# A change to a kernel

A Trainium2 kernel in raw Bass. Each change is traced through the code before it is run; then its result is given, and at the end why.

## The inputs

From the reference program:

~~~python
D_MODEL = 1024
BATCH = 1
SEQ = 256
DEPTH = 2
N_A_LAYERS = max(1, DEPTH // 2)
N_B_LAYERS = DEPTH - N_A_LAYERS
DIFF_HEADS = 8
DIFF_QK_DIM = 64
DIFF_V_DIM = 2 * DIFF_QK_DIM
T5_BUCKETS = 32
T5_MAX_DISTANCE = 128
MLA_HEADS = 16
MLA_QK_NOPE = 128
MLA_QK_ROPE = 64
MLA_V_DIM = 128
MLA_Q_LORA = 512
MLA_KV_LORA = 256
ROPE_BASE = 10000.0
D_FF = 2816
CONV_WIDTH = 3
PLE_DIM = 256
Q_BLOCK = 128
RMS_EPS = 1e-6
NEG_INF = -1e30
POS_OFFSET_MAX = 1024
GRID_W = 64
CTX_LEN = 256
N_MIXERS = 2
HEAD_DIM = 64
NORM_EPS = 1e-6
ATTN_SCALE = HEAD_DIM ** -0.5
A_HEADS = 16
A_KV_HEADS = 4
A_GROUP = A_HEADS // A_KV_HEADS
A_WIDTH = A_HEADS * HEAD_DIM
A_KV_WIDTH = A_KV_HEADS * HEAD_DIM
A_IN = 2 * A_WIDTH + 2 * A_KV_WIDTH
ROPE_THETA = 10000.0
ROPE_AXIS_DIM = HEAD_DIM // 2
ROPE_HALF = ROPE_AXIS_DIM // 2
B_HEADS = 16
B_WIDTH = B_HEADS * HEAD_DIM
B_IN = 4 * B_WIDTH
WIN_R = 8
WIN_C = 16
N_A_LAYERS_2 = (DEPTH + N_MIXERS - 1) // N_MIXERS
N_B_LAYERS_2 = DEPTH // N_MIXERS
def setup_inputs(seed=0):
    out = dict(first_inputs(seed))
    for name, value in second_inputs(seed + 1).items():
        if name != "x":
            out[name + "_2"] = value
    return out
def setup_inputs(seed=0):
    import zlib
    import numpy as np
    out = dict(_drawn_inputs(seed))
    spreads = {}
    factors = {'a_lam_k1': 8.0,
     'a_lam_q2': 8.0,
     'kv_norm': 4.726,
     'ckv_norm': 4.801,
     'k_nope_norm': 8.0,
     'k_pe_norm': 8.0,
     'b_cq_norm': 8.0,
     'b_q_nope_norm': 8.0,
     'b_q_pe_norm': 8.0,
     'ffn_conv_b': 3.682,
     'ple_norm': 6.194,
     'ctx_2': 4.431,
     'norm_g_2': 8.0,
     'b_mod_2': 8.0,
     'a_q_norm_g_2': 8.0,
     'a_k_norm_g_2': 8.0,
     'b_rpb_2': 64.0,
     'final_norm_g_2': 7.911}
    for name, (base, spread) in spreads.items():
        noise = np.random.default_rng([zlib.crc32(name.encode()), seed]).standard_normal(out[name].shape)
        drawn = base * np.exp(spread * noise) if base else spread * noise
        out[name] = __import__('jax').numpy.asarray(drawn.astype(out[name].dtype))
    for name, factor in factors.items():
        out[name] = (out[name] * factor).astype(out[name].dtype)
    return out
~~~

## The kernel

This version passes the check below. Parts that the changes do not touch are left out, as marked.

~~~python
import math
from contextlib import ExitStack
import numpy as np
import concourse.bass as bass
from concourse import mybir
F32 = mybir.dt.float32
F32R = mybir.dt.float32r
BF16 = mybir.dt.bfloat16
I32 = mybir.dt.int32
ACT = mybir.ActivationFunctionType
ALU = mybir.AluOpType
AX = mybir.AxisListType.X
# ... lines 13 to 16 left out
FF = 2816
FT = FF // P
# ... lines 19 to 26 left out
PLAIN = 16
CHUNKS = 8
GROUPS = 4
# ... lines 30 to 36 left out
START = {}
# ... lines 38 to 109 left out
def program(nc, x_tok, wst, wmod, vec, cst, x_t, ctx_t, p_t, pos, pos4, tab, rpb, lam4, grow, y_t):
    with ExitStack() as ctx:
        def sb(name, shape, dt=F32):
            return ctx.enter_context(nc.sbuf_tensor(name, shape, dt))
        def sem(name):
            return ctx.enter_context(nc.semaphore(name))
# ... lines 116 to 128 left out
        HSQ = sb("HSQ", [P, 2, 512])
        HRS = sb("HRS", [P, 2, 512])
# ... lines 131 to 134 left out
        HH = sb("HH", [P, 2, T], F32R)
        HL = sb("HL", [P, 2, T], F32R)
# ... lines 137 to 173 left out
        UB = ATT[:, :, :, :].rearrange("p a b c -> p (a b c)")
        U = [UB[:, 0:516].rearrange("p (a t) -> p a t", a=2), UB[:, 516:1032].rearrange("p (a t) -> p a t", a=2)]
        CB = [UB[:, 1032:1544].rearrange("p (a t) -> p a t", a=2), HSQ[:, 0, :].rearrange("p (a t) -> p a t", a=2)]
        SG = [HRS[:, 0, 0:T], HRS[:, 1, 0:T]]
        HID = [HRS[:, 0, T:2 * T], HRS[:, 1, T:2 * T]]
# ... lines 179 to 209 left out
        PRB = [ATP[:, :, :], RSQ[:, :, :], HSQ[:, :, :]]
# ... lines 211 to 226 left out
        def token_sum(b, n):
            return SM[:, 56 + 8 * (b % 2):56 + 8 * (b % 2) + n]
        def token_scale(b, n):
            return SM[:, 16 + 8 * (b % 2):16 + 8 * (b % 2) + n]
        def flat2(ap, i):
            return ap[:, 2 * i:2 * i + 2, :].rearrange("p n t -> p (n t)")
        def bc(ap, n):
            return ap.unsqueeze(1).broadcast_to([P, n, ap.shape[1]])
        G = [ctx.enter_context(nc.psum_tensor(f"G{i}", [P, 512], F32)) for i in range(2)]
        AA = ctx.enter_context(nc.psum_tensor("A", [P, 2048], F32))
        RO = ctx.enter_context(nc.psum_tensor("R", [P, 1024], F32))
        A = [AA[:, 512 * i:512 * i + 512] for i in range(4)]
        R, O = RO[:, 0:512], RO[:, 512:1024]
        ST = [R, O]
        w_raw = [sem(f"w_raw{i}") for i in range(RAWS)]
        w_hi, w_lo, w_used = sem("w_hi"), sem("w_lo"), sem("w_used")
        bank_free = [sem("bank_free0"), sem("bank_free1")]
        in_vec, in_cst, in_x, in_cx, in_tab, in_p, in_nb, in_lam = (
            sem("in_vec"), sem("in_cst"), sem("in_x"), sem("in_cx"), sem("in_tab"), sem("in_p"), sem("in_nb"),
            sem("in_lam"))
        x_hi, x_lo, x_full = sem("x_hi"), sem("x_lo"), sem("x_full")
        h_upd = sem("h_upd")
        tm_mm, tm_sq, tm_ss, tm_rt, tm_rc, tm_ap, tm_tr, tm_ev, tm_xl, tm_v, in_row = (
            sem("tm_mm"), sem("tm_sq"), sem("tm_ss"), sem("tm_rt"), sem("tm_rc"), sem("tm_ap"), sem("tm_tr"),
            sem("tm_ev"), sem("tm_xl"), sem("tm_v"), sem("in_row"))
        row_sq, row_mm, row_rt, row_ok = sem("row_sq"), sem("row_mm"), sem("row_rt"), sem("row_ok")
        row_tr, row_col = sem("row_tr"), sem("row_col")
        hn_sq, hn_ss, hn_rt, hn_rc, hn_ok, hn_tr = (sem("hn_sq"), sem("hn_ss"), sem("hn_rt"), sem("hn_rc"),
                                                    sem("hn_ok"), sem("hn_tr"))
        rp_mm, rp_a, rp_b, rp_ok = sem("rp_mm"), sem("rp_a"), sem("rp_b"), sem("rp_ok")
        at_s, at_b, at_mx, at_ex, at_rc, at_lm, at_pa, at_p, at_t, at_tc, at_pv, at_g, at_oh, at_o = (
            sem("at_s"), sem("at_b"), sem("at_mx"), sem("at_ex"), sem("at_rc"), sem("at_lm"), sem("at_pa"), sem("at_p"),
            sem("at_t"), sem("at_tc"), sem("at_pv"), sem("at_g"), sem("at_oh"), sem("at_o"))
# ... lines 260 to 266 stand in the diff
                                                      sem("t_near"), sem("t_far"))
        r_dve, r_sin = sem("r_dve"), sem("r_sin")
        l_dve, l_exp, l_ok = sem("l_dve"), sem("l_exp"), sem("l_ok")
        m_zero, m_sil, m_used, m_y, m_tr, m_ok = (sem("m_zero"), sem("m_sil"), sem("m_used"), sem("m_y"), sem("m_tr"),
                                                  sem("m_ok"))
        m_raw = [sem(f"m_raw{i}") for i in range(RMS)]
        sum_step = sem("sum_step")
        r_raw = [sem(f"r_raw{i}") for i in range(2)]
        r_vec = [sem(f"r_vec{i}") for i in range(2)]
        h_sq = sem("h_sq")
        mask_ok = sem("mask_ok")
        z_ok = sem("z_ok")
        fin_sq, out_g, out_p = sem("fin_sq"), sem("out_g"), sem("out_p")
        nb_ok, small_ok, out_t, y_out = sem("nb_ok"), sem("small_ok"), sem("out_t"), sem("y_out")
        ao_x = sem("ao_x")
        in_gain = sem("in_gain")
        in_x2, in_xt, x_sq = sem("in_x2"), sem("in_xt"), sem("x_sq")
        XS = {}
        n = 0
        for name, m in (("l0", 8), ("l0_o", 8), ("ffn0", 8), ("pg0", 8), ("l1", 16),
                        ("ffn1", 8), ("pg1", 8), ("ac", 8), ("a", 8), ("b", 8), ("bc", 8)):
            n += m
            XS[name] = n
        RSW = {}
        n = 0
        SUMMED = {"ffn0": RSQ, "pg0": RSQ, "l1": RSQ, "ac": ATP, "ffn1": RSQ, "pg1": RSQ, "a": RSQ}
        for name, k in (("l0", 0), ("ffn0", 1), ("pg0", 2), ("l1", 3), ("ac", 5), ("ffn1", 4), ("pg1", 6),
                        ("a", 7), ("b", 8), ("bc", 9), ("fin", 10)):
            m = 0 if k == 0 else 1 if name in SUMMED else 4
            RSW[name] = (n, m, k)
            n += m
        SQP = {"pg0": [RSQ[:, 0, :], RSQ[:, 1, :], HSQ[:, 1, :], RSQ[:, 1, :]]}
        for name in ("l1", "pg1", "a"):
# ... lines 300 to 311 left out
        def _(sp):
            def panel(p, slot, freed):
                if freed is not None:
                    sp.wait_ge(w_lo, freed)
# ... lines 316 to 330 left out
            with sp.Fori(1, turns) as i:
# ... lines 332 to 341 left out
        def _(pe):
# ... lines 343 to 356 left out
            def x_come(fresh, k, kt, per=1):
                if isinstance(fresh, list):
# ... lines 359 to 363 left out
            def gemm_unit(u, p, first, kt, x, ncol, width=T, xh=XH, xl=XL, fresh=None, per=1, out=None):
# ... lines 365 to 367 left out
                for c in range(ncol):
                    for k in range(kt):
# ... lines 370 to 375 left out
                        at = x[k] if isinstance(x, list) else x + k
# ... lines 377 to 382 left out
                        if i % PT == PT - 1:
                            m.then_inc(w_used, 1)
# ... lines 385 to 423 left out
            def token_unit(u, x, width, per, fresh=None, midway=None):
# ... lines 425 to 432 left out
                for k in range(kt):
# ... lines 434 to 443 left out
                    if k % per == per - 1 or k == kt - 1:
                        m.then_inc(w_used, 1)
# ... lines 446 to 484 left out
            def head_unit(tag, order, width, ready):
                kt = max(k for _, k in order) + 1
                done = 0
                for n, (c, k) in enumerate(order):
# ... lines 489 to 502 left out
                    if now > done:
                        m.then_inc(w_used, now - done)
# ... lines 505 to 509 left out
            def attention(s, scores, value, filler=0, behind=None, meanwhile=(0, 0), first=0, last=None, ready=()):
                units = attn_units(s)
                width = 1 if s == "l0" else 2
                for n in range(first, len(units) + 3 if last is None else last):
# ... lines 514 to 522 left out
                    def turn():
                        if 2 <= n <= len(units) + 1:
                            nk = units[n - 2][2]
                            a = AU0[s] + n - 2
                            for u, copied in ready:
                                if n - 2 == u:
                                    pe.wait_ge(tm_v, copied)
                            pe.wait_ge(at_p, a + 1)
                            if a >= 1:
                                pe.wait_ge(at_tc, a)
                            for c in range(width):
                                for k in range(nk):
                                    m = nc.tensor.transpose(ST[c][:, k * P:(k + 1) * P],
                                                            PRB[a % 3][:, c, k * P:(k + 1) * P], IDT)
                            m.then_inc(at_t, 1)
                    def values():
                        if n >= 3 and units[n - 3][4]:
                            p, qt, nk, job, last = units[n - 3]
# ... lines 541 to 545 left out
                    if s == "a":
                        turn()
                        values()
                    else:
                        values()
                        turn()
# ... lines 552 to 572 left out
            def first_unit(u, at4):
# ... lines 574 to 577 left out
                for k in range(KD):
# ... lines 579 to 588 left out
                    if k % 2:
                        m.then_inc(w_used, 1)
# ... lines 591 to 629 left out
                    m.then_inc(hn_tr, 1)
            pe.wait_ge(tm_ev, 8)
            pe.wait_ge(tm_v, 4)
            fill(12)
            pe.wait_ge(bias_ok, 1)
            attention("l0", scores_l0, value_l0, 5)
            fill(14)
            heads_turn(0)
            fill(6)
            heads_turn(1)
            fill(6)
            for u in range(4):
                gemm_unit(U0["l0_o"] + u, START["l0_o"] + 2 * u, 0, KD, 8, 2,
                          fresh=[XS["l0_o"] - 4] * 4 + [XS["l0_o"]] * 4 if u == 0 else None)
            turn_modulators(A[0], 1)
            def ffn(layer):
                tag = f"ffn{layer}"
                p0, u0 = START[tag], U0[tag]
                hb = FT * layer
                def hidden(par, pslot, bslot, free, p):
                    pe.wait_ge(bank_free[bslot], free)
                    for c in range(2):
                        take(p + c)
                        for k in range(KD):
                            wh, wl = wtile((pslot + c) % SPL, k)
                            m = mm3(G[bslot][:, c * T:(c + 1) * T], wh, wl, XH[:, k, :], XL[:, k, :],
                                    k == 0, k == KD - 1)
                        m.then_inc(w_used, 1)
                def down(par, pslot, ready, p, first, last):
                    take(p)
                    pe.wait_ge(f_h, ready)
                    for c in range(KD):
# ... lines 662 to 667 stand in the diff
                    for c in range(2):
                        take(p0 + c)
                        for k in ks:
                            x_come(XS[tag], k, KD)
                            wh, wl = wtile((p0 + c) % SPL, k)
                            m = mm3((A[3] if c else G[u0 % 2])[:, 0:T], wh, wl, XH[:, k, :], XL[:, k, :], k == 0, k == KD - 1)
                        if k == KD - 1:
                            m.then_inc(w_used, 1)
                row_stats(tag)
                hidden(1, p0 + 2, (u0 + 1) % 2, (u0 + 1) // 2, p0 + 2)
                def tile(j, i=0):
                    q = p0 + 4 + 3 * (j - 2)
                    hidden(j % 2, q, (u0 + j) % 2, i * 2 + (u0 + j) // 2, i * 12 + q)
                    down(j % 2, q + 2, i * 4 + (hb + j - 1), i * 12 + (q + 2), j == 2, False)
                if layer == 0:
                    pe.wait_ge(m_ok, 1)
                v0 = CHUNKS // 2 * layer
                def modulated(buf, turn, start=False, stop=False):
                    pe.wait_ge(r_vec[buf], turn + (v0 + 1))
                    pe.wait_ge(r_raw[buf], turn * 16 + 16 * (v0 + 1))
                    modulate(SV[:, buf, :], buf, start, stop)
                for j in range(2, 7):
                    tile(j)
                modulated(0, 0, start=True)
                with pe.Fori(0, 3) as i:
                    tile(7, i)
                    tile(8, i)
                    modulated(1, i)
                    tile(9, i)
                    tile(10, i)
                    modulated(0, i + 1)
                tile(19)
# ... lines 700 to 702 left out
                down(0, p0 + 64, hb + FT - 1, p0 + 64, False, False)
                down(1, p0 + 65, hb + FT, p0 + 65, False, True)
# ... lines 705 to 741 left out
            for u, (name, g, kt, panels) in enumerate(TOKEN):
                if u == len(TOKEN) - 1:
# ... lines 744 to 746 left out
                    attention("l1", scores_l1, value_l1, last=2)
# ... lines 748 to 779 left out
            def gemm_wide(tag, n, fresh=None, u0=0):
                for u in range(u0, n):
# ... lines 782 to 797 left out
            def wide_unit(u, fresh, at4, at6):
                name, g, end = WIDE[u]
                for k in range(KD):
# ... lines 801 to 810 left out
                    if k % 2:
                        m.then_inc(w_used, 1)
# ... lines 813 to 856 left out
            for u in gemm_wide("a_z", 8):
# ... lines 858 to 861 left out
                elif u == 6:
                    pe.wait_ge(tm_ev, TBLOCKS + 12)
                    pe.wait_ge(rp_ok, RP["a_k"] + 2)
                    attention("a", scores_a, value_a, last=2)
            first_o = head_unit("a_o", [(0, k) for k in range(KD)], 2 * T, lambda k: pe.wait_ge(at_o, 2 * k + 2))
            attention("a", scores_a, value_a, first=2, last=4)
# ... lines 868 to 884 left out
            for u in range(5, 8):
                part_o(u, bank(U0["a_o"] + u)[:, T:512], 8).then_inc(w_used, 1)
# ... lines 887 to 896 left out
            def value_unit(g, midway=None):
                for k in range(KD):
# ... lines 899 to 907 left out
                    if k % 2:
                        m.then_inc(w_used, 1)
# ... lines 910 to 925 left out
            def first_scores():
                pe.wait_ge(tm_v, TVALS + 8)
                attention("b", scores_b, value_b, last=2)
# ... lines 929 to 938 left out
            for c in range(2):
# ... lines 940 to 944 left out
                m.then_inc(w_used, 1)
# ... lines 946 to 949 left out
        def _(dv):
# ... lines 951 to 957 left out
            def split_lo(p, slot, raw):
                dv.wait_ge(w_hi, p + 1)
                v.tensor_tensor(WL[:, slot, :], RAW[:, raw, :], WH[:, slot, :].bitcast(F32),
                                ALU.subtract).then_inc(w_lo, 1)
            def ahead(p):
                while nxt[0] < min(p + SPL, NPAN):
                    split_lo(nxt[0], nxt[0] % SPL, nxt[0] % RAWS)
                    nxt[0] += 1
            def used(p):
                dv.wait_ge(w_used, p)
# ... lines 968 to 973 left out
            def x_rest(src, gain, xb, n, k0=0):
                for k in range(k0, n):
                    xn[0] += 1
                    dv.wait_ge(x_hi, xn[0])
                    at = xb[k] if isinstance(xb, list) else xb + k
                    v.scalar_tensor_tensor(XL[:, at, :], src[:, k, :], col(gain, k),
                                           XH[:, at, :].bitcast(F32), ALU.mult, ALU.subtract).then_inc(x_lo, 1)
            def two(u):
                return G[u % 2][:, :].rearrange("p (a t) -> p a t", a=2)
            def evac(u, end, dst, buf):
                used(end)
                v.tensor_tensor(dst, two(u), bc(RST[:, buf, :], 2), ALU.mult).then_inc(bank_free[u % 2], 1)
            def evac_plain(u, end, dst):
                used(end)
# ... lines 988 to 994 left out
            def scaled(s, n):
# ... lines 996 to 1002 left out
                if s == "l0":
                    p0, p1 = PRB[a % 3][:, 0, 0:nk * P], PRB[a % 3][:, 1, 0:nk * P]
                    v.tensor_scalar(p1, p1, rc[:, 1:2], LAM, ALU.mult, ALU.mult).then_inc(at_lm, 1)
                    dv.wait_ge(at_lm, a + 1)
                    v.scalar_tensor_tensor(p0, p0, rc[:, 0:1], p1, ALU.mult, ALU.add).then_inc(at_p, 1)
# ... lines 1008 to 1012 left out
            def attention(s, bias, take_out=None, first=0, last=None, done=0):
                units = attn_units(s)
                for n in range(first, len(units) + 4 if last is None else last):
# ... lines 1016 to 1047 left out
            link(v.tensor_tensor(TD, TAB3, PREV3, ALU.subtract))
            for i in range(3):
# ... lines 1050 to 1052 left out
                if i < 2:
                    link(v.tensor_tensor(TREST, TD, THI, ALU.subtract))
# ... lines 1055 to 1150 left out
            link(v.tensor_tensor(SM[:, 3:4], SM[:, 7:8], SM[:, 6:7], ALU.subtract))
            link(v.tensor_scalar(LAM, SM[:, 3:4], -LAM_INIT, None, ALU.add))
            link(v.tensor_scalar(SUBG, col("sub"), 1.0 - LAM_INIT, None, ALU.mult))
            v.memset(SM[:, 33:34], 0.0).then_inc(bias_ok, 1)
# ... lines 1155 to 1171 left out
            def heads_rest(g):
                for tt in range(2):
# ... lines 1174 to 1176 left out
                    v.scalar_tensor_tensor(XL[:, 8 + 4 * g:12 + 4 * g, t], A[2 * g + tt].rearrange("p (k t) -> p k t", k=4), SUBG,
                                           XH[:, 8 + 4 * g:12 + 4 * g, t].bitcast(F32), ALU.mult,
                                           ALU.subtract).then_inc(x_lo, 2)
# ... lines 1180 to 1204 left out
            def add_out(tag, per, gain, late):
                for u in range(4):
# ... lines 1207 to 1213 left out
                    used(e)
# ... lines 1215 to 1226 left out
            def modulated_rest(layer, r, ks):
                for k in ks:
                    xn[0] += 1
                    dv.wait_ge(x_hi, xn[0])
                    v.scalar_tensor_tensor(XL[:, 8 * r + k, :], XT[r][:, k, :], MD[:, layer, r, k:k + 1],
                                           XH[:, 8 * r + k, :].bitcast(F32), ALU.add, ALU.subtract).then_inc(x_lo, 1)
            def modulated(layer, r, src, ks):
                modulated_full(layer, r, src, ks)
                modulated_rest(layer, r, ks)
            def ffn(layer):
                tag = f"ffn{layer}"
                p0, u0, hb = START[tag], U0[tag], FT * layer
                for b in range(2):
                    v.memset(U[b][:, :, 0:2], 0.0).then_inc(f_zero, 1)
                dv.wait_ge(f_zero, 2 * layer + 2)
                def tile(b, bslot, j, p, n):
                    dv.wait_ge(w_used, p)
                    if isinstance(j, int) and j == 0:
                        v.tensor_tensor(U[b][:, 0, 2:2 + T], G[bslot][:, 0:T], RST[:, 0, :], ALU.mult)
                        v.tensor_tensor(U[b][:, 1, 2:2 + T], A[3][:, 0:T], RST[:, 0, :], ALU.mult).then_inc(bank_free[bslot], 1)
                        return
                    v.tensor_tensor(U[b][:, :, 2:2 + T], G[bslot][:, :].rearrange("p (a t) -> p a t", a=2),
                                    bc(RST[:, 0, :], 2), ALU.mult).then_inc(bank_free[bslot], 1)
                def conv(b, j, n):
                    dv.wait_ge(f_c, 2 * n + 2)
                    for a in range(2):
                        w1 = V[:, bass.ds(j + VC[f"cw1_{layer}"] + FT * a, 1)]
                        v.scalar_tensor_tensor(CB[b][:, a, :], U[b][:, a, 1:1 + T], w1, CB[b][:, a, :], ALU.mult,
                                               ALU.add).then_inc(f_s1, 1)
                    for a in (1, 0):
                        dv.wait_ge(f_s1, 2 * n + a + 1)
                        w0 = V[:, bass.ds(j + VC[f"cw0_{layer}"] + FT * a, 1)]
                        v.scalar_tensor_tensor(CB[b][:, a, :], U[b][:, a, 0:T], w0, CB[b][:, a, :], ALU.mult,
                                               ALU.add).then_inc(f_g if a else f_a, 1)
                row_factor(tag, 0)
                ahead(p0 + 2)
                for j in range(2):
# ... lines 1264 to 1274 stand in the diff
                    turn(j % 2, (u0 + j) % 2, j, p, p + 3, p + 3, hb + j)
                    if j == 5:
                        dv.wait_ge(p_hi, layer + 1)
                        v.tensor_tensor(XL[:, 8:10, :], PIN[:, layer, :, :], XH[:, 8:10, :].bitcast(F32),
                                        ALU.subtract).then_inc(p_lo, 1)
                    if layer == 1 and j == 2:
# ... lines 1281 to 1294 stand in the diff
                a, b = f"pp{layer}", f"pg{layer}"
                ahead(START[b] - 2)
                x_rest(H, f"ple{layer}", GATE[layer], KD)
                ahead(START[b] + 1)
                def added(u):
                    dv.wait_ge(p_sg, 4 * layer + u + 1)
                    evacuated(dv, U0[a] + u)
                    v.tensor_tensor(PG[:, u % 2, :], PG[:, u % 2, :], flat2(PJ, u), ALU.mult).then_inc(p_m, 1)
                    dv.wait_ge(p_m, 4 * layer + u + 1)
                    v.tensor_tensor(flat2(H, u), flat2(H, u), PG[:, u % 2, :], ALU.add).then_inc(h_upd, 1)
                def tiles(u):
                    if layer == 0:
                        x_rest(H, "attn1", 0, 2 * u + 2, 2 * u)
                    else:
                        modulated_rest(0, 1, range(2 * u, 2 * u + 2))
                for u in range(4):
                    e = START[b] + 2 * u + 2
                    if u == 0:
                        row_factor(b, 0)
# ... lines 1314 to 1323 stand in the diff
                if layer == 0:
                    ahead(e + 1)
            ffn(0)
            ple(0)
            x_rest(H, "kvn", 8, 4)
            ahead(START["l1_dq"] + 3)
            x_rest(H, "kvn", 8, KD, 4)
            def token_rest(u):
                at, n = (0, 4) if u == 0 else (4, 2)
                for tt in range(2):
                    b = TBLK[u] + tt
                    dv.wait_ge(tm_ev, b + 1)
                    v.tensor_tensor(XL[:, at:at + n, tt * P:(tt + 1) * P],
                                    A[2 + tt][:, 0:n * P].rearrange("p (k t) -> p k t", k=n),
                                    XH[:, at:at + n, tt * P:(tt + 1) * P].bitcast(F32), ALU.subtract).then_inc(tm_xl, 1)
            for u, (name, g, kt, panels) in enumerate(TOKEN):
                outs = [G[0][:, :], G[1][:, :]] if u % 2 else A[0:2]
                if u == 0:
                    ahead(START["l1_dq"] + 3)
                    dv.wait_ge(row_rt, RSW["l1"][2] + 1)
                    v.reciprocal(RCOL[:, :], RCOL[:, :]).then_inc(row_ok, 1)
                    dv.wait_ge(row_ok, RSW["l1"][2] + 1)
                    dv.wait_ge(in_row, 16)
                elif u == 1:
                    ahead(TEND[0] + 1)
                    token_rest(0)
                ahead(TEND[u] - 1)
                if u == len(TOKEN) - 1:
                    attention("l1", no_bias, None, 0, 2)
                    scaled("l1", 2)
                if name == "ukv":
                    if u < len(TOKEN) - 1:
# ... lines 1356 to 1396 left out
            def out_l1(un, o, j):
                dv.wait_ge(at_oh, un[0] + 1)
                v.tensor_tensor(flat2(XL, un[0]), o[:, :], flat2(XH, un[0]).bitcast(F32), ALU.subtract).then_inc(at_g, 1)
# ... lines 1400 to 1474 left out
            for u in range(5):
                e = START["a_o"] + u + 1
                ahead(e)
                used(e)
# ... lines 1479 to 1481 left out
            def late_c(u):
                used(START["a_o"] + u + 1)
# ... lines 1484 to 1499 left out
            for u in range(4):
                e = START["b_q"] + 2 * u + 2
                ahead(e)
                used(e)
# ... lines 1504 to 1529 left out
            for u in range(4):
                e = START["b_o"] + 2 * u + 2
                ahead(e)
                if u < 3:
                    used(e)
                g = G[(U0["b_o"] + u) % 2]
                for c in range(2):
                    t = 2 * u + c
                    if u == 3:
                        used(e - 1 + c)
# ... lines 1540 to 1547 left out
        def _(ac):
            act = nc.scalar.activation
            nxt = [0]
            def split_hi(p, slot, raw, landed):
                ac.wait_ge(w_raw[raw], landed)
                if not isinstance(p, int) or p >= SPL:
                    ac.wait_ge(w_used, p - SPL + 1)
                act(WH[:, slot, :], RAW[:, raw, :], ACT.Copy).then_inc(w_hi, 1)
            def ahead(p):
                while nxt[0] < min(p + SPL, NPAN):
                    n = nxt[0]
                    split_hi(n, n % SPL, n % RAWS, 16 * (n // RAWS + 1))
                    nxt[0] += 1
# ... lines 1561 to 1563 left out
            def x_high(src, gain, xb, n, ready, free=None, k0=0):
                if free is not None:
                    ac.wait_ge(w_used, free)
                for k in range(k0, n):
                    ready(k)
                    act(XH[:, xb[k] if isinstance(xb, list) else xb + k, :], src[:, k, :], ACT.Copy, scale=col(gain, k)).then_inc(x_hi, 1)
# ... lines 1570 to 1573 left out
            def attention(s, out=None, first=0, last=None):
                units = attn_units(s)
                width = 1 if s == "l0" else 2
                for n in range(first, len(units) + 4 if last is None else last):
                    if 2 <= n <= len(units) + 1:
                        p, qt, nk, job, last = units[n - 2]
# ... lines 1580 to 1649 left out
            for u, (name, g, end) in enumerate(FIRST):
# ... lines 1651 to 1663 left out
                for tt in range(2):
# ... lines 1665 to 1667 left out
                    else:
                        ac.wait_ge(w_used, end)
# ... lines 1670 to 1706 left out
                for u in range(4):
                    e = START[tag] + per * (u + 1)
                    ahead(e - 1)
                    if late and u == 3:
                        x_high(H, gain, 0, 6, after(tag), e - 1)
                    elif u and not late:
                        x_high(H, gain, 0, 2 * u, after(tag), None, 2 * u - 2)
                    ahead(e)
                x_high(H, gain, 0, KD, after(tag), e if late else None, 6)
            splits("l0_o", 2, "ffn0", False)
            def ffn(layer):
                tag = f"ffn{layer}"
                p0, u0, hb = START[tag], U0[tag], FT * layer
                ahead(p0 + 1)
                root(tag, 0, D)
                if layer == 1:
                    root("ac", 1, D, R[:, T:2 * T])
                ahead(p0 + 2)
                def conv(b, bslot, freed, j, n):
                    ac.wait_ge(bank_free[bslot], freed)
                    if not isinstance(n, int) or n >= 2:
                        ac.wait_ge(f_h, n - 1)
                    for a in range(2):
                        act(CB[b][:, a, :], U[b][:, a, 2:2 + T], ACT.Identity,
                            bias=V[:, bass.ds(j + VC[f"cb_{layer}"] + FT * a, 1)],
                            scale=V[:, bass.ds(j + VC[f"cw2_{layer}"] + FT * a, 1)]).then_inc(f_c, 1)
                def gate(b, n):
                    ac.wait_ge(f_g, n + 1)
                    act(SG[b], CB[b][:, 1, :], ACT.Silu).then_inc(f_sg, 1)
                ahead(p0 + 3)
                conv(0, u0 % 2, u0 // 2 + 1, 0, hb)
                gate(0, hb)
# ... lines 1739 to 1750 stand in the diff
                    p = p0 + 4 + 3 * (j - 2)
                    turn(j % 2, (u0 + j) % 2, (u0 + j) // 2 + 1, j, p, p + 3, lands(p), hb + j)
# ... lines 1753 to 1763 stand in the diff
                a, b = f"pp{layer}", f"pg{layer}"
                def projected(u):
                    g = U0[a] + u
                    ac.wait_ge(w_used, START[a] + u // 2 + 1)
                    act(flat2(PJ, u), G[g % 2][:, :] if u < 2 else A[u - 2], ACT.Copy).then_inc(bank_free[g % 2], 1)
                after_gate = "a" if layer else "l1"
                def squared(i, name=b):
                    if name == after_gate:
                        ac.wait_ge(h_upd, 8 * layer + 5 + i)
                        if i == 0:
                            ac.wait_ge(row_mm, RSW[name][0])
                    if i == 3:
                        ac.wait_ge(sum_step, SUM0[name] + 1)
                    act(SQP[name][i], flat2(H, i), ACT.Square).then_inc(h_sq, 1)
                s = START[b]
                ahead(s - 2)
                x_high(H, f"ple{layer}", GATE[layer], 6, updated(8 * layer))
                projected(0)
                x_high(H, f"ple{layer}", GATE[layer], KD, updated(8 * layer), None, 6)
                projected(1)
                ahead(s - 1)
                squared(0)
                squared(1)
                ahead(s)
                squared(2)
                squared(3)
                projected(2)
                projected(3)
                ac.wait_ge(m_used, PLAIN + CHUNKS * (layer + 1))
                act(YS, O, ACT.Copy).then_inc(m_y, 1)
                load_table(ACT.Sqrt)
                ahead(s + 1)
                root(b, 0, D)
# ... lines 1797 to 1805 stand in the diff
                        squared(u, after_gate)
                    if layer == 0:
                        x_high(H, "attn1", 0, 2 * u + 2, updated(4), None, 2 * u)
                    else:
                        modulated(0, 1, 0, range(2 * u, 2 * u + 2))
                    if u < 3 or layer == 0:
                        squared(u, after_gate)
                if layer == 0:
                    ahead(e + 1)
                load_table(ACT.Sqrt)
            def modulated(layer, r, n, ks):
                for k in ks:
                    ac.wait_ge(x_full, n + k + 1)
                    act(XH[:, 8 * r + k, :], XT[r][:, k, :], ACT.Identity, bias=MD[:, layer, r, k:k + 1]).then_inc(x_hi, 1)
            ffn(0)
            ple(0)
            x_high(H, "kvn", 8, 4, always, START["l1_dq"])
            ahead(START["l1_dq"] + 3)
            x_high(H, "kvn", 8, KD, always, None, 4)
            def token_out(u):
                name, g, kt, panels = TOKEN[u]
                for tt in range(2):
                    ac.wait_ge(tm_tr, TBLK[u] + tt + 1)
                    src = A[2 + tt].rearrange("p (k t) -> p k t", k=4)
                    t = slice(tt * P, (tt + 1) * P)
                    if name == "dq":
                        i = act(XH[:, 0:4, t], src, ACT.Copy)
                    elif name == "ckv":
                        act(KP[:, t], src[:, 2, :], ACT.Copy, scale=col("kpe"))
                        i = act(XH[:, 4:6, t], src[:, 0:2, :], ACT.Copy)
                    elif name == "uqp":
                        i = act(QP[:, 4 * g:4 * g + 4, t], src, ACT.Copy, scale=QG["l1p"])
# ... lines 1838 to 1855 left out
            for u, (name, g, kt, panels) in enumerate(TOKEN):
# ... lines 1857 to 1870 left out
                for tt in range(2):
                    if tt == 0:
                        ac.wait_ge(tm_mm, len(FIRST) + u + 1)
                    else:
                        ac.wait_ge(w_used, TEND[u])
# ... lines 1876 to 1922 left out
            for u, (name, g, end) in enumerate(WIDE):
# ... lines 1924 to 1928 left out
                def squared(tt):
# ... lines 1930 to 1932 left out
                    else:
                        ac.wait_ge(w_used, end)
# ... lines 1935 to 1952 left out
            for u in range(7):
                e = START["a_z"] + u + 1
                ahead(e)
                ac.wait_ge(w_used, e)
# ... lines 1957 to 1973 left out
            for u in range(4):
                e = START["b_z"] + 2 * u + 2
                ahead(e)
                ac.wait_ge(w_used, e)
# ... lines 1978 to 1980 left out
            for g in range(2):
# ... lines 1982 to 1985 left out
                for tt in (2, 3, 0, 1) if g else range(4):
                    if tt < 3:
                        ac.wait_ge(tm_mm, len(FIRST) + len(TOKEN) + 9 + 3 * g + tt + 1)
                    else:
                        ac.wait_ge(w_used, e)
# ... lines 1991 to 2012 left out
        def _(gp):
# ... lines 2014 to 2052 left out
                def ready(i):
                    gp.wait_ge(h_upd, base + per * (i + 1))
                return ready
            def always(i):
                pass
            gp.wait_ge(t_tab, 1)
            for c in range(1, 4):
                for j in range(16):
                    n = 16 * c + j
                    st = g.tensor_scalar(STEP[c][:, j * T:(j + 1) * T], POSF, TKEY[:, n:n + 1], None, ALU.is_ge)
                st.then_inc(t_more, 1)
            def gated(s, place):
                for n in range(AT_JOBS[s]):
                    j = AJ0[s] + n
                    m = j - AJ0["a"]
                    xh, xl = place(n)
                    gp.wait_ge(at_g, j + 1)
                    g.tensor_copy(xh, TMP[m % 2]).then_inc(at_oh, 1)
                    gp.wait_ge(at_oh, AT_JOBS["l1"] + m + 1)
                    g.tensor_tensor(xl, TMP[m % 2], xh.bitcast(F32), ALU.subtract).then_inc(at_o, 1)
            def rope(r, dst, cos):
                gp.wait_ge(rp_mm, r + 1)
                g.tensor_tensor(dst, dst, cos, ALU.mult).then_inc(rp_b, 1)
                gp.wait_ge(rp_b, r + 1)
                gp.wait_ge(rp_a, r + 1)
                g.tensor_tensor(dst, dst, ATP[:, r % 2, 0:T], ALU.add).then_inc(rp_ok, 1)
            def ffn(layer):
                hb, p0 = FT * layer, START[f"ffn{layer}"]
                def hidden(b, n, free):
                    if free is not None:
                        gp.wait_ge(w_used, free)
                    gp.wait_ge(f_sg, n + 1)
# ... lines 2085 to 2092 stand in the diff
                gathers(layer, 0, 0)
                gathers(layer, 1, 0)
                for j in range(2, 6):
                    hidden(j % 2, hb + j, p0 + 3 * j + 1)
                with gp.Fori(0, GROUPS - 1) as i:
                    for d in range(4):
# ... lines 2099 to 2105 stand in the diff
                    if i >= RMS:
                        gp.wait_ge(m_used, i - RMS + 1)
                    gp.dma_start(RN[:, i % RMS, :], wmod[i // 2].rearrange("p (h c) -> (p h) c", h=2)[P * (i % 2):P * (i % 2) + P, :]).then_inc(m_raw[i % RMS], 16)
            def gathers(layer, k, i):
                first, used = CHUNKS * (layer + 1), PLAIN + CHUNKS * layer
                if k < 2:
                    gp.wait_ge(m_used, used)
                else:
                    gp.wait_ge(m_used, i * 2 + (used + k - 1))
                vectors = SC[:, k, :] if k < 2 else SC[:, bass.ds(i * 2 + k, 1), :].rearrange("p a c -> p (a c)")
                g.tensor_copy(SV[:, k % 2, :], vectors).then_inc(r_vec[k % 2], 1)
                src = wmod[first + k] if k < 2 else wmod[bass.ds(i * 2 + (first + k), 1)].rearrange("a p c -> p (a c)")
                gp.dma_start(RM[:, k % 2, :, :].rearrange("p g c -> p (g c)"), src).then_inc(r_raw[k % 2], 16)
            gp.dma_start(PIN, p_t).then_inc(in_p, 16)
            gp.dma_start(GROW, grow.broadcast_to([P, 768])).then_inc(in_row, 16)
            gp.wait_ge(t_mm, 1)
            panels(0, 2)
            gp.wait_ge(t_mm, 2)
            panels(2, 4)
            gp.wait_ge(bias_ok, 1)
            def head_squares(h):
                gp.wait_ge(at_g, h + 1)
                if h == 4:
                    gp.wait_ge(hn_ss, 1)
                o = OTOK[:, :, h * P:(h + 1) * P]
                g.tensor_tensor(HRS[:, :, (h % 4) * P:(h % 4 + 1) * P], o, o, ALU.mult).then_inc(hn_sq, 1)
            nextp = 4
            for h in range(8):
                upto = min(PLAIN, 6 + (10 * h + 35) // 8)
                panels(nextp, upto)
                nextp = upto
                head_squares(h)
# ... lines 2138 to 2181 left out
def _ffn_tiles(w_in, w_out):
    a = _tiles(w_in[:, :FF]).reshape(FT, KD, P, P)
    g = _tiles(w_in[:, FF:]).reshape(FT, KD, P, P)
    o = w_out.reshape(FT, P, KD, P).transpose(0, 2, 1, 3)
    out = [a[0], g[0], a[1], g[1]]
    for j in range(2, FT):
        out += [a[j], g[j], o[j - 2]]
    return np.concatenate(out + [o[FT - 2], o[FT - 1]])
# ... lines 2190 to 2311 left out
~~~

## The check

Each version is built for the chip and then run in the instruction-level simulator with its race detector on. The run must end, and the outputs must be finite and agree with the reference within bounds. A version can fail by a data race, a semaphore race, a deadlock, NaN or inf, wrong values, a read of memory that it has not written, or a refusal by the build. The simulator fills memory that was never written with NaN and refuses most reads of bytes that still belong to an earlier tile.

## Change 1, to the kernel above

~~~diff
--- before.py
+++ after.py
@@ -260,7 +260,7 @@
         q_gain = sem("q_gain")
         f_c, f_s1, f_g, f_a, f_sg, f_hid, f_hh, f_h = (sem("f_c"), sem("f_s1"), sem("f_g"), sem("f_a"), sem("f_sg"),
                                                        sem("f_hid"), sem("f_hh"), sem("f_h"))
-        f_zero, bias_ok = sem("f_zero"), sem("bias_ok")
+        f_zero, bias_ok, f_dn, f_end = sem("f_zero"), sem("bias_ok"), sem("f_dn"), sem("f_end")
         p_hi, p_lo, p_sg, p_m = sem("p_hi"), sem("p_lo"), sem("p_sg"), sem("p_m")
         v_ok, cq_ok, x_norm, dve_step = sem("v_ok"), sem("cq_ok"), sem("x_norm"), sem("dve_step")
         t_tab, t_step, t_more, t_mm, t_near, t_far = (sem("t_tab"), sem("t_step"), sem("t_more"), sem("t_mm"),
@@ -662,6 +662,8 @@
                         wh, wl = wtile(pslot % SPL, c)
                         m = mm3(A[c // 2][:, (c % 2) * T:(c % 2 + 1) * T], wh, wl, HH[:, par, :], HL[:, par, :],
                                 first and c % 2 == 0, last)
+                        if last and c in (1, 3, 5):
+                            m.then_inc(f_dn, 1)
                     m.then_inc(w_used, 1)
                 pe.wait_ge(bank_free[u0 % 2], u0 // 2)
                 for ks in (range(6), range(6, KD)):
@@ -1264,11 +1266,25 @@
                     tile(j, (u0 + j) % 2, j, p0 + 2 * j + 2, hb + j)
                     ahead(p0 + 3 + j)
                     conv(j, j, hb + j)
-                def turn(b, bslot, j, p, s, r, n):
+                def last_hidden(b, n):
+                    dv.wait_ge(w_used, p0 + 3 * FT - 2)
+                    dv.wait_ge(f_sg, n + 1)
+                    dv.wait_ge(f_a, n + 1)
+                    v.tensor_tensor(HID[b], CB[b][:, 0, :], SG[b], ALU.mult).then_inc(f_end, 1)
+                    v.tensor_tensor(HH[:, b, :], CB[b][:, 0, :], SG[b], ALU.mult).then_inc(f_end, 1)
+                    dv.wait_ge(f_h, n)
+                    dv.wait_ge(f_end, 2 * layer + 2)
+                    v.tensor_tensor(HL[:, b, :], HID[b], HH[:, b, :].bitcast(F32), ALU.subtract).then_inc(f_h, 1)
+                def turn(b, bslot, j, p, s, r, n, last=False):
                     split_lo(p + 3, s % SPL, (r + 0) % RAWS)
                     tile(b, bslot, j, p + 2, n)
+                    if last:
+                        conv(b, j, n)
                     split_lo(p + 4, (s + 1) % SPL, (r + 1) % RAWS)
-                    conv(b, j, n)
+                    if last:
+                        last_hidden(b, n)
+                    else:
+                        conv(b, j, n)
                     split_lo(p + 5, (s + 2) % SPL, (r + 2) % RAWS)
                 for j in range(2, 6):
                     p = p0 + 4 + 3 * (j - 2)
@@ -1281,14 +1297,21 @@
                         row_factor("ac", 1)
                     elif layer == 1 and j < 5:
                         modulated_full(0, 1, CX, range(4 * j - 12, 4 * j - 8))
-                with dv.Fori(0, GROUPS) as i:
+                def trip(i):
                     for d in range(4):
                         p = p0 + 16 + 3 * d
-                        turn(d % 2, (u0 + d) % 2, i * 4 + (6 + d), i * 12 + p, p + 3, p + 3, i * 4 + (hb + 6 + d))
+                        turn(d % 2, (u0 + d) % 2, i * 4 + (6 + d), i * 12 + p, p + 3, p + 3, i * 4 + (hb + 6 + d),
+                             isinstance(i, int) and d == 3)
+                with dv.Fori(0, GROUPS - 1) as i:
+                    trip(i)
+                trip(GROUPS - 1)
                 nxt[0] = p0 + 67
                 ahead(p0 + 65)
                 for b in range(4):
-                    used(p0 + 66)
+                    if b < 3:
+                        dv.wait_ge(f_dn, 3 * layer + b + 1)
+                    else:
+                        used(p0 + 66)
                     v.tensor_tensor(H[:, 2 * b:2 * b + 2, :], H[:, 2 * b:2 * b + 2, :],
                                     A[b][:, :].rearrange("p (a t) -> p a t", a=2), ALU.add).then_inc(h_upd, 1)
             def ple(layer):
@@ -1314,10 +1337,10 @@
                     if u >= 2:
                         dv.wait_ge(h_upd, 8 * layer + 4 + u - 1)
                     evac(U0[b] + u, e, PG[:, u % 2, :].rearrange("p (a t) -> p a t", a=2), 0)
+                    ahead(e)
                     if u:
                         tiles(u - 1)
                     added(u)
-                    ahead(e)
                     if u < 3:
                         ahead(e + 1)
                 tiles(3)
@@ -1739,12 +1762,18 @@
                 ahead(p0 + 4)
                 conv(1, (u0 + 1) % 2, (u0 + 1) // 2 + 1, 1, hb + 1)
                 gate(1, hb + 1)
-                def turn(b, bslot, freed, j, p, s, lands, n):
+                def turn(b, bslot, freed, j, p, s, lands, n, last=False):
                     split_hi(p + 3, s % SPL, s % RAWS, lands[0])
+                    if last:
+                        conv(b, bslot, freed, j, n)
                     split_hi(p + 4, (s + 1) % SPL, (s + 1) % RAWS, lands[1])
-                    conv(b, bslot, freed, j, n)
+                    if last:
+                        gate(b, n)
+                    else:
+                        conv(b, bslot, freed, j, n)
                     split_hi(p + 5, (s + 2) % SPL, (s + 2) % RAWS, lands[2])
-                    gate(b, n)
+                    if not last:
+                        gate(b, n)
                 def lands(p):
                     return [16 * ((p + 3 + d) // RAWS + 1) for d in range(3)]
                 for j in range(2, 6):
@@ -1753,11 +1782,14 @@
                     if j == 4:
                         ac.wait_ge(in_p, 16)
                         act(XH[:, 8:10, :], PIN[:, layer, :, :], ACT.Copy).then_inc(p_hi, 1)
-                with ac.Fori(0, GROUPS) as i:
+                def trip(i):
                     for d in range(4):
                         p = p0 + 16 + 3 * d
                         turn(d % 2, (u0 + d) % 2, i * 2 + ((u0 + 6 + d) // 2 + 1), i * 4 + (6 + d), i * 12 + p, p + 3,
-                             [i * 32 + x for x in lands(p)], i * 4 + (hb + 6 + d))
+                             [i * 32 + x for x in lands(p)], i * 4 + (hb + 6 + d), isinstance(i, int) and d == 3)
+                with ac.Fori(0, GROUPS - 1) as i:
+                    trip(i)
+                trip(GROUPS - 1)
                 nxt[0] = p0 + 67
                 ahead(p0 + 65)
             def ple(layer):
@@ -1797,9 +1829,9 @@
                 load_table(ACT.Sigmoid)
                 for u in range(4):
                     e = s + 2 * u + 2
+                    ahead(e)
                     evacuated(ac, U0[b] + u)
                     act(PG[:, u % 2, :], PG[:, u % 2, :], ACT.Sigmoid).then_inc(p_sg, 1)
-                    ahead(e)
                     if u < 3:
                         ahead(e + 1)
                     elif layer == 1:
@@ -2085,8 +2117,8 @@
                     gp.wait_ge(f_a, n + 1)
                     g.tensor_tensor(HID[b], CB[b][:, 0, :], SG[b], ALU.mult).then_inc(f_hid, 1)
                     g.tensor_tensor(HH[:, b, :], CB[b][:, 0, :], SG[b], ALU.mult).then_inc(f_hh, 1)
-                    gp.wait_ge(f_hid, n + 1)
-                    gp.wait_ge(f_hh, n + 1)
+                    gp.wait_ge(f_hid, n + (1 - layer))
+                    gp.wait_ge(f_hh, n + (1 - layer))
                     g.tensor_tensor(HL[:, b, :], HID[b], HH[:, b, :].bitcast(F32), ALU.subtract).then_inc(f_h, 1)
                 hidden(0, hb, None)
                 hidden(1, hb + 1, None)
@@ -2099,7 +2131,7 @@
                         hidden(d % 2, i * 4 + (hb + 6 + d), i * 12 + (p0 + 3 * d + 19))
                         if d % 2:
                             gathers(layer, 2 + d // 2, i)
-                for j in range(18, FT):
+                for j in range(18, FT - 1):
                     hidden(j % 2, hb + j, p0 + 3 * j + 1)
             def panels(first, end):
                 for i in range(first, end):
~~~

### Trace

1. Hunks, in order.
- Semaphores `f_dn` and `f_end` are added.
- PE `down`: `f_dn` +1 at c = 1, 3, 5 when `last` (banks A[0..2]).
- DVE ffn: `last_hidden` is new (HID, HH, HL, `f_end`, `f_h`). `turn` gains `last`, which moves `conv` before the second split and puts `last_hidden` before the third.
- DVE loop: three register trips plus one unrolled. The H additions for b < 3 wait on `f_dn`.
- DVE ple: `ahead(e)` comes before `tiles` and `added`.
- ACT `turn`: `conv` and `gate` move earlier in the last tile. The loop is split in the same way.
- ACT ple: `ahead(e)` comes before the sigmoid.
- GpSimd `hidden`: the waits on `f_hid` and `f_hh` become `n + (1 - layer)`.
- GpSimd tail: `range(18, FT - 1)`.

2. Constants. FT = 22. The trip step is 12 panels with `i * 32` on the landing counts, so 12/RAWS·16 = 32 and RAWS = 6. `ahead(p0 + 4)` precedes a first turn that splits p0+7, so SPL = 3. Both divide 12, so the slots written without `i` are right in the unrolled trip too. Trip 3, d = 3: j = 21, p = 36 + p0+16+9 = p0+61, n = hb+21. DVE and ACT now run i = 0, 1, 2 in the loop (j = 6..17) and j = 18..21 unrolled, so no tile is lost. `conv` accepts a plain integer j, as it does for j = 0..5. In `tile`, the test `j == 0` is false for 18..21. In ACT, `n >= 2` and `p >= SPL` hold for these integers, so their waits are still issued.

3. Does every tile still get exactly one hidden product? GpSimd runs 0, 1, 2..5, three trips of four (6..17), then 18, 19, 20, which is 21 products. DVE runs 21. `f_h` therefore rises 22 per layer, matching `down(1, ..., hb + FT, ...)`. `f_hid` and `f_hh` rise 21 per layer. In layer 0 at n = 20 the wait is 21, reached by the 21st product. In layer 1 at n = 22 the wait is 22 = 21 + 1, and at n = 42 it is 42 = 21 + 21. The counts are exact, so HL on GpSimd never reads HID or HH before they complete.

4. Can the DVE and GpSimd increments of `f_h` be confused? DVE waits `f_h >= n` = hb+21 before its own `f_h` increment, so all 21 of GpSimd's are in. PE's wait for hb+21 can be met only by GpSimd, and the wait for hb+22 needs DVE. In layer 1 GpSimd's first increment waits `f_sg >= 23`. That comes from ACT's gate, after a DVE `tile` of layer 1. DVE gets there only past `used(p0 + 66)`, which needs PE past `f_h >= 22`. The increments are ordered.

5. Are the buffers free when `last_hidden` writes them? b = 1. HH[:,1] and HL[:,1] were last read by down for tile 19. Tile 21 uses panels p0+61 and p0+62 for hidden, and p0+63 for that down, with `f_h` at hb+20. The wait `p0 + 3 * FT - 2` = p0+64 is met only when panel p0+63 is used up, so the reads are complete. HID[1] was read last by GpSimd's hidden 19; PE passed `f_h >= hb+20` before that down, so the same wait covers it. CB[1] and SG[1] inputs: `f_a >= n+1` and `f_sg >= n+1` close them.

6. DVE reading its own HID and HH: the Trainium skill's VectorE page says the drain does not make a same-engine read after write safe. `dv.wait_ge(f_end, 2 * layer + 2)` follows two increments per layer: 2 in layer 0, 4 in layer 1. That closes it. Operands: HH is float32r in SBUF, written as DVE already writes XL; no GpSimd or PSUM operand is involved.

7. Later overwriting: ACT's `conv` at n = 22 waits `f_h >= 21`, which frees CB[0] and SG[0] from hidden 20. At n = 23 it waits `f_h >= 22`, which is the DVE increment, so CB[1] and SG[1] are free. GpSimd's layer 1 write of HID[1] waits `f_sg >= 24`, behind that conv. Ordered.

8. Does the last turn hang? ACT: split p0+64 needs `w_used` p0+62 (hidden's first panel). conv needs DVE's `tile`, which needs p0+63. Split p0+65 needs p0+63. gate needs DVE's `f_g`. Split p0+66 needs p0+64. DVE: split p0+64 needs ACT's first split; `tile`; conv needs `f_c` from ACT's conv, which now precedes both second splits; split p0+65; `last_hidden` needs p0+64, `f_sg` and GpSimd's hidden 20; split p0+66. PE's down at p0+63 needs that panel, split by the turn of j = 20 (p0+58+5). No wait points backwards.

9. The tail: `ahead(p0 + 65)` splits p0+67, for which ACT waits `w_used` p0+65, given by down(0). That needs `f_h` hb+21 and panel p0+64, both already available. No cycle.

10. H additions. PE increments `f_dn` on the last instruction for c = 1, 3, 5, which finish A[0], A[1], A[2]. DVE waits 3·layer + b + 1: 1, 2, 3 and then 4, 5, 6, the exact totals. Could DVE read a bank that PE is writing? Each A[i] is 512 fp32, one 2 KiB bank, and c = 2 onward goes to later banks. The Trainium skill's PSUM page says matmuls finish in program order and that different banks run clean. A[3] keeps `used(p0 + 66)`. PE's next use of A[0], A[1] has its wait in left-out lines, but `h_upd` is still raised after the reads, in the same order. Does anything need XH early? All hidden matmuls are done before panel p0+63, so gate-input writes after an earlier `h_upd` meet no reader in ffn.

11. ple: u = 0, e = s+2. ACT's `ahead(e)` splits s+4, needing `w_used` s+2, which is unit 0's end and does not depend on ACT's sigmoid. DVE, after `evac`, has waited the same count, so its split needs only ACT's. u = 1: ACT reaches `ahead(s+4)` after x_high and `squared(0)`, which need `h_upd` from `added(0)`, already issued by DVE in u = 0. u = 3, layer 1: ACT's `ahead(s+8)` needs unit 3 done. Unit 3's bank was freed by evac(1). `tiles(2)` on DVE waits for ACT's modulated tiles of u = 2, earlier in ACT's queue. Only the position of `tiles` moves later, so XL is never written sooner. Closed.

12. Weighing: no fault was met on the printed lines. The riskiest new accesses are DVE's writes to HID, HH and HL, closed by `dv.wait_ge(w_used, p0 + 3 * FT - 2)` together with `dv.wait_ge(f_h, n)`, and the early reads of A[0..2], closed by `f_dn`. The residue is the left-out PE waits around A. The forecast is a pass.

Verdict before the run: it passes the check (chance of passing: 88 in 100).

### Result

The version passed the check. It also gave the right result on a Trainium2 chip.

## Why change 1 passed

A near version failed with a semaphore race:

~~~text
SemaphoreRace: DVE (I-9736) increments semaphore 170:f_hid from 21 to 22 and is not ordered after Pool (I-14483)'s wait for it >= 21, which can be met by Pool (I-14480) (incremented it to 21) and also by this update: on hardware the wait may pass after either.
~~~

From that version to this one (the hunks that bear on the fault; 2 others are left out):

~~~diff
--- before.py
+++ after.py
@@ -261,5 +261,5 @@
         f_c, f_s1, f_g, f_a, f_sg, f_hid, f_hh, f_h = (sem("f_c"), sem("f_s1"), sem("f_g"), sem("f_a"), sem("f_sg"),
                                                        sem("f_hid"), sem("f_hh"), sem("f_h"))
-        f_zero, bias_ok, f_dn = sem("f_zero"), sem("bias_ok"), sem("f_dn")
+        f_zero, bias_ok, f_dn, f_end = sem("f_zero"), sem("bias_ok"), sem("f_dn"), sem("f_end")
         p_hi, p_lo, p_sg, p_m = sem("p_hi"), sem("p_lo"), sem("p_sg"), sem("p_m")
         v_ok, cq_ok, x_norm, dve_step = sem("v_ok"), sem("cq_ok"), sem("x_norm"), sem("dve_step")
@@ -1271,9 +1271,8 @@
                     dv.wait_ge(f_sg, n + 1)
                     dv.wait_ge(f_a, n + 1)
-                    v.tensor_tensor(HID[b], CB[b][:, 0, :], SG[b], ALU.mult).then_inc(f_hid, 1)
-                    v.tensor_tensor(HH[:, b, :], CB[b][:, 0, :], SG[b], ALU.mult).then_inc(f_hh, 1)
+                    v.tensor_tensor(HID[b], CB[b][:, 0, :], SG[b], ALU.mult).then_inc(f_end, 1)
+                    v.tensor_tensor(HH[:, b, :], CB[b][:, 0, :], SG[b], ALU.mult).then_inc(f_end, 1)
                     dv.wait_ge(f_h, n)
-                    dv.wait_ge(f_hid, n + 1)
-                    dv.wait_ge(f_hh, n + 1)
+                    dv.wait_ge(f_end, 2 * layer + 2)
                     v.tensor_tensor(HL[:, b, :], HID[b], HH[:, b, :].bitcast(F32), ALU.subtract).then_inc(f_h, 1)
                 def turn(b, bslot, j, p, s, r, n, last=False):
@@ -2119,6 +2118,6 @@
                     g.tensor_tensor(HID[b], CB[b][:, 0, :], SG[b], ALU.mult).then_inc(f_hid, 1)
                     g.tensor_tensor(HH[:, b, :], CB[b][:, 0, :], SG[b], ALU.mult).then_inc(f_hh, 1)
-                    gp.wait_ge(f_hid, n + 1)
-                    gp.wait_ge(f_hh, n + 1)
+                    gp.wait_ge(f_hid, n + (1 - layer))
+                    gp.wait_ge(f_hh, n + (1 - layer))
                     g.tensor_tensor(HL[:, b, :], HID[b], HH[:, b, :].bitcast(F32), ALU.subtract).then_inc(f_h, 1)
                 hidden(0, hb, None)
~~~

The place most likely to break was the hand-over of the last hidden product from Pool to DVE, through semaphores that both engines might raise.

In the near version DVE's two products of the last tile raised `f_hid` and `f_hh`. Nothing on DVE ahead of them waits for Pool's `gp.wait_ge(f_hid, n + 1)` of tile 20 or for the increment that it counts: `f_sg`, `f_a` and `w_used` do not depend on either, and `dv.wait_ge(f_h, n)` came only afterwards. In layer 0 that Pool wait is for 21. The message names the pair: DVE raises `f_hid` from 21 to 22, unordered after Pool's wait for >= 21, which Pool's own increment to 21 can also meet. DVE's increment is not ordered after Pool's increment to 21 either; either order would have made it safe.

Here DVE raises `f_end` instead, which in the printed lines only DVE raises and waits on. `f_hid` and `f_hh` are Pool's alone and rise 21 per layer, so layer 1's waits become `n + (1 - layer)`: 22 at n = 22, 42 at n = 42. `f_h` stays shared, but DVE raises it only after `dv.wait_ge(f_h, n)`, that is, after Pool's last increment of the layer.

In the kernel before the change Pool made all 22 products, so the increments had one source.

The trace in hindsight. Steps 3, 4 and 6 decided it: exact counts for `f_hid` and `f_hh`, `f_h` raised by DVE only behind `f_h >= n`, and `f_end` waited at 2 and 4.

Step 5 is loosely worded, not wrong, in "PE passed `f_h >= hb+20` before that down". The down at panel p0+63 is for tile 19, whose `f_h` wait is hb+20, so the count is right, but it is PE's wait within that down, after `take(p)`; the conclusion stands, since `w_used` p0+64 comes after it.

Step 10 rested on left-out lines for PE's next use of the A banks, and step 11 partly on left-out `evacuated`; the pass settles both in the simulator. Step 11 is false in "Only the position of `tiles` moves later": `added` moves behind `ahead(e)` too, and on ACT so do `evacuated` and the sigmoid. The conclusion stands, since XL is still never written sooner. The chip run gave the right result.

To carry over. When part of one engine's work moves to another, check each semaphore the moved instructions raise: either each of the new engine's increments is ordered after the old waits that it could meet in place of an increment that they counted, or after the increments that they counted, or the new engine gets its own semaphore and the old counts are recomputed per layer.
